# Three gated sequence mixers followed by a grouped mixture of experts

A Trainium2 kernel in Tile, and a series of changes to it. Each change is traced through the code, then its result is given.

The kernel normalises and modulates 256 tokens, runs three sequence mixers whose gated outputs are summed in `mT`, projects that sum into the residual `x1`, and then applies 32 experts in 4 groups before a final normalisation. Most large products split both operands into a high and a low `F32R` part and add three matmuls in PSUM, where four banks of tag `mm` collect a group's expert output and tag `ms` serves short-lived results. Most weights arrive through `raw` tiles of the pools `st` and `pd`; ScalarE and VectorE split them into `hi` and `lo` tiles for TensorE. Each group gathers up to 128 tokens into `XG0` and `XG1` tiles, and a conditional block after group 2 handles members ranked 128 or higher. Semaphores and slots are derived from the tiles each instruction reads and writes, so a tile's slot passes on only after its last reader.

## The inputs

The reference program's inputs, by name, type and shape:

~~~text
x: float32 [1, 256, 2048]
c: float32 [1, 2048]
norm_mix_g: float32 [1, 2048]
norm_moe_g: float32 [1, 2048]
final_g: float32 [2048]
w_ada: float32 [1, 2048, 12288]
b_ada: float32 [1, 12288]
w_in: float32 [1, 2048, 14344]
ml_conv: float32 [1, 4, 2048]
ml_i_bias: float32 [1, 4]
ml_f_bias: float32 [1, 4]
s5_lam_re: float32 [1, 64, 64]
s5_lam_im: float32 [1, 64, 64]
s5_log_dt: float32 [1, 64]
s5_b_re: float32 [1, 64, 64, 16]
s5_b_im: float32 [1, 64, 64, 16]
s5_c_re: float32 [1, 64, 16, 64]
s5_c_im: float32 [1, 64, 16, 64]
s5_d: float32 [1, 1024]
s5_w_glu: float32 [1, 1024, 1024]
p_sb: float32 [1, 1024, 2048]
p_s5: float32 [1, 1024, 2048]
p_ml: float32 [1, 1024, 2048]
w_out: float32 [1, 2048, 2048]
moe_w_group: float32 [1, 2048, 4]
moe_b_group: float32 [1, 4]
moe_w_router: float32 [1, 2048, 32]
moe_b_router: float32 [1, 32]
moe_w1: float32 [1, 32, 2048, 256]
moe_w3: float32 [1, 32, 2048, 256]
moe_w2: float32 [1, 32, 256, 2048]
~~~

## The kernel

This version passes the check below. Parts that the changes do not touch are left out, as marked.

~~~python
import math
from contextlib import ExitStack
import numpy as np
import concourse.bass as bass
import concourse.tile as tile
from concourse import mybir
from concourse._compat import with_exitstack
F32 = mybir.dt.float32
F32R = mybir.dt.float32r
I32 = mybir.dt.int32
AF = mybir.ActivationFunctionType
ALU = mybir.AluOpType
AX = mybir.AxisListType
PSUM = bass.MemoryType.PSUM
P = 128
D = 2048
T = 256
W = 1024
NE = 32
FF = 256
EPS = 1e-6
COL = dict(sbq=0, sbk=1024, sbv=2048, u=3072, mlq=4096, mlk=5120, mlv=6144, mlo=7168, gates=8192,
           g_sb=8200, g_s5=10248, g_ml=12296)
CONST_COLS = 6 * 128 + 2 + 512 + 16 + 12
def const_array():
    p = np.arange(128)[:, None]
    f = np.arange(128)[None, :]
    parts = [
        (p == f), (p < f), (p <= f), (p > f), np.ones((128, 128)), np.broadcast_to(f, (128, 128)),
        (p // 16) % 2 == np.arange(2)[None, :],
        (p[:, :, None] == np.arange(4)[None, :, None]).repeat(128, 2).reshape(128, 512),
        np.broadcast_to(np.eye(4).reshape(1, 16), (128, 16)),
        np.broadcast_to(np.concatenate([np.arange(4), np.arange(8)])[None, :], (128, 12)),
    ]
    return np.ascontiguousarray(np.concatenate([np.asarray(a, np.float32) for a in parts], axis=1))
@with_exitstack
def kernel_body(ctx: ExitStack, tc: tile.TileContext, A, out, dbg=None):
    nc = tc.nc
    dbg = dbg or {}
    def pool(name, **kw):
        return ctx.enter_context(tc.tile_pool(name=name, **kw))
# ... lines 42 to 44 left out
    def psum(tag, name):
        return ps.tile([P, 512], F32, tag=tag, name=name)
    cst = cp.tile([P, CONST_COLS], F32, name="cst")
# ... lines 48 to 59 left out
    eps_t = cp.tile([P, 1], F32, name="eps_t")
    nc.gpsimd.memset(eps_t, EPS)
    def cols4(v):
        return v.rearrange("(j p k) -> p j k", p=P, k=4)
    craw = cp.tile([P, 4, 4], F32, name="craw")
    nc.gpsimd.dma_start(out=craw, in_=cols4(A["c"]))
    ball = cp.tile([P, 24, 4], F32, name="ball")
    nc.gpsimd.dma_start(out=ball, in_=cols4(A["b_ada"]))
    gmix = cp.tile([P, 4, 4], F32, name="gmix")
    nc.gpsimd.dma_start(out=gmix, in_=cols4(A["norm_mix_g"]))
    gmoe = cp.tile([P, 4, 4], F32, name="gmoe")
    nc.gpsimd.dma_start(out=gmoe, in_=cols4(A["norm_moe_g"]))
    ccol = cp.tile([P, 4, 4], F32, name="ccol")
    nc.scalar.activation(ccol, craw, AF.Silu)
    hT = [cp.tile([P, 16, T], F32R, tag=f"H{i}", name=f"hT{i}") for i in range(2)]
    def load_raw(src_ap, shape, name, rp=None, bufs=None):
        raw = (rp or st).tile([P, 2048], F32, tag="raw", bufs=bufs, name=name)
        n = 1
        for s in shape:
            n *= s
        names = "abc"[:len(shape)]
        v = raw[:, :n]
        if len(shape) > 1:
            kw = {names[i]: shape[i] for i in range(len(shape))}
            v = v.rearrange(f"p ({' '.join(names)}) -> p {' '.join(names)}", **kw)
        nc.sync.dma_start(out=v, in_=src_ap)
        return v
    def split(src, shape, name):
        hi = st.tile([P, 1024], F32R, tag="hi", name=name + "h")
        lo = st.tile([P, 1024], F32R, tag="lo", name=name + "l")
        names = "abc"[:len(shape)]
        kw = {names[i]: shape[i] for i in range(len(shape))}
        hv, lv = hi, lo
        if len(shape) > 1:
            pat = f"p ({' '.join(names)}) -> p {' '.join(names)}"
            hv, lv = hi.rearrange(pat, **kw), lo.rearrange(pat, **kw)
        nc.scalar.copy(out=hv, in_=src)
        nc.vector.tensor_tensor(out=lv, in0=src, in1=hv.bitcast(F32), op=ALU.subtract)
        return hv, lv
    def wsplit(src_ap, name):
        raw = load_raw(src_ap, (4, 512), name)
        parts = [split(raw[:, 2 * h:2 * h + 2, :], (2, 512), f"{name}_{h}") for h in range(2)]
        return lambda kk: (parts[kk // 2][0][:, kk % 2], parts[kk // 2][1][:, kk % 2])
    def mm3(o, lhs, rhs, start, stop, **kw):
        nc.tensor.matmul(o, lhsT=lhs[0], rhs=rhs[0], start=start, stop=False, **kw)
        nc.tensor.matmul(o, lhsT=lhs[0], rhs=rhs[1], start=False, stop=False, **kw)
        nc.tensor.matmul(o, lhsT=lhs[1], rhs=rhs[0], start=False, stop=stop, **kw)
    bg = dict(fn=None)
    def tick():
        if bg["fn"] is not None:
            bg["fn"]()
    class ChanChunk:
        def __init__(self, name, src, nk, mov, tag, evac):
            self.name, self.src, self.nj, self.mov, self.tag, self.evac = name, src, nk // 4, mov, tag, evac
# ... lines 114 to 130 left out
        def run(self):
            for j in range(self.nj):
                self.step(j)
    class TokChunk:
        def __init__(self, name, src, nk, mov, tag, evac):
            self.name, self.src, self.nj, self.mov, self.tag, self.evac = name, src, nk // 4, mov, tag, evac
# ... lines 137 to 150 left out
    def rows4(mat, c0):
        return lambda j: mat[512 * j:512 * j + 512, c0:c0 + 512].rearrange("(p k) c -> p k c", k=4)
    def rows_kp(mat, c0):
        return lambda j: mat[512 * j:512 * j + 512, c0:c0 + 512].rearrange("(k p) c -> p k c", p=P)
    def transpose(o, i, n):
        nc.tensor.transpose(o, i, ident[:n, :n])
    def scoped(name, **kw):
        es = ExitStack()
        return es, es.enter_context(tc.tile_pool(name=name, bufs=1, reuse_waits="tile", **kw))
# ... lines 160 to 162 left out
    x_sb = pap.tile([P, 2, D], F32, name="x_sb")
    modc = cp.tile([P, 6, 16], F32, name="modc")
    G1 = cp.tile([P, 16], F32, name="G1")
    def ada_cols(v, acc, ncols, kcols):
        pt = psum("ms", f"adac{v}_{kcols}")
        n = ncols // 128
        for q in range(n):
            blk, kk = divmod(q, 4)
            nc.tensor.matmul(pt[:, q:q + 1], lhsT=acc[:, blk * 512 + kk:(blk + 1) * 512:4], rhs=ones[:, 0:1],
                             start=True, stop=True)
        nc.vector.tensor_tensor(out=modc[:, v, kcols:kcols + n], in0=pt[:, :n],
                                in1=ball[:, 4 * v + kcols // 4:4 * v + (kcols + n) // 4, :], op=ALU.add)
    def ada_first(v, j):
        acc = pbp.tile([P, 1024], F32, tag="acc", bufs=1, name=f"acc{v}_{j}")
# ... lines 177 to 187 left out
    def ada_rest():
        for v in (2, 3, 4, 5):
            for half in range(2):
                acc = pbp.tile([P, 1024], F32, tag="acc", bufs=1, name=f"accr{v}_{half}")
# ... lines 192 to 207 left out
    ss = cp.tile([P, 2], F32, name="ss")
    rstd = cp.tile([P, 2], F32, name="rstd")
    def norm_x():
        nc.scalar.dma_start(out=x_sb, in_=A["x"].rearrange("(t p) d -> p t d", p=P))
        for tt in range(2):
            junk = st.tile([P, D], F32, tag="raw", name=f"junk{tt}")
            nc.scalar.activation(junk, x_sb[:, tt, :], AF.Square, accum_out=ss[:, tt:tt + 1])
        nc.scalar.activation(rstd, ss, AF.Sqrt, bias=eps_t, scale=1.0 / D)
        nc.vector.reciprocal(rstd, rstd)
        for tt in range(2):
            nc.vector.tensor_scalar(x_sb[:, tt, :], x_sb[:, tt, :], rstd[:, tt:tt + 1], None, op0=ALU.mult)
    def hT_block(j):
# ... lines 220 to 222 left out
        h = pap.tile([P, 4, T], F32, tag="htmp", name=f"h{j}")
# ... lines 224 to 239 left out
    def s5_params():
        sp = pap
        n = [0]
        def t32():
            n[0] += 1
            return sp.tile([32, 128], F32, tag=f"s{n[0]}", name=f"s5t{n[0]}")
# ... lines 246 to 248 left out
        ldt = sp.tile([32, 2], F32, name="ldt")
# ... lines 250 to 252 left out
        def v2(t):
            return t.rearrange("p (g q) -> p g q", g=2)
        V = nc.vector
# ... lines 256 to 260 left out
        MAGIC = 12582912.0
        C1, C2 = 6.28125, 1.9350051879882812e-03
        C3 = 2 * math.pi - C1 - C2
        def reduce_sin(dst, arg, pre):
            nn, r = t32(), t32()
            V.tensor_scalar(nn, arg, pre / (2 * math.pi), MAGIC, op0=ALU.mult, op1=ALU.add)
            V.tensor_scalar(nn, nn, MAGIC, None, op0=ALU.subtract)
            V.tensor_scalar(r, arg, pre, None, op0=ALU.mult)
            for c in (C1, C2, C3):
                V.scalar_tensor_tensor(r, nn, -c, r, op0=ALU.mult, op1=ALU.add)
            V.tensor_scalar(r, r, 3.1415925, -3.1415925, op0=ALU.min, op1=ALU.max)
            nc.scalar.activation(dst, r, AF.Sin)
# ... lines 273 to 313 left out
        LR = cp.tile([P, 2, 32], F32, name="LR")
        LI = cp.tile([P, 32], F32, name="LI")
        LIn = cp.tile([P, 32], F32, name="LIn")
        cf = sp.tile([P, 2, 32], F32, name="cf")
# ... lines 318 to 324 left out
        br = sp.tile([P, 32, 16], F32, name="br")
        bi = sp.tile([P, 32, 16], F32, name="bi")
        nc.gpsimd.dma_start(out=br, in_=A["s5_b_re"].rearrange("(j g) p h -> (g p) j h", g=2))
        nc.gpsimd.dma_start(out=bi, in_=A["s5_b_im"].rearrange("(j g) p h -> (g p) j h", g=2))
        bbd = sp.tile([P, 2, 32, 2, 16], F32, name="bbd")
        nc.gpsimd.memset(bbd, 0.0)
        ta = sp.tile([P, 32, 16], F32, name="ta")
        tb = sp.tile([P, 32, 16], F32, name="tb")
        def cb(r):
            return cf[:, r, :, None].to_broadcast([P, 32, 16])
# ... lines 335 to 341 left out
        BT = pbp.tile([P, 8, 2, 128], F32, tag="BT", name="BT")
# ... lines 343 to 351 left out
        CT = pbp.tile([P, 8, 2, 128], F32, tag="CT", name="CT")
        for r, nm in enumerate(("s5_c_re", "s5_c_im")):
            cc = sp.tile([P, 8, 64], F32, tag="cc", name=f"cc{r}")
            nc.gpsimd.dma_start(out=cc, in_=A[nm].rearrange("(u g) h p -> (g h) u p", g=8))
            cx = sp.tile([P, 8, 2, 64], F32, tag="cx", name=f"cx{r}")
# ... lines 357 to 364 left out
        stg = sp.tile([72, 128], F32, name="stg")
# ... lines 366 to 369 left out
        tapd = cp.tile([P, 72], F32, name="tapd")
# ... lines 371 to 373 left out
    def ev_copy(dst, c0, scale=None):
        def f(i, b):
            o = dst[:, c0 + 2 * i:c0 + 2 * i + 2, :]
            if scale is None:
                nc.scalar.copy(out=o, in_=b)
            else:
                nc.scalar.activation(o, b, AF.Copy, scale=scale)
        return f
    def ev_conv(dst, c0, q0):
        def f(i, b):
            for m in range(2):
                ct = 2 * i + m
                o = dst[:, ct, :]
                tap = s5["tap"]
                col = q0 + c0 + ct
                nc.vector.tensor_scalar(o, b[:, m, :], tap[:, 3, col:col + 1], None, op0=ALU.mult)
                for s in range(1, 4):
                    nc.vector.scalar_tensor_tensor(o[:, s:], b[:, m, :T - s], tap[:, 3 - s, col:col + 1],
                                                   o[:, s:], op0=ALU.mult, op1=ALU.add)
            o2 = dst[:, 2 * i:2 * i + 2, :]
            nc.scalar.activation(o2, o2, AF.Silu)
        return f
    def ev_tok(dst):
        def f(tt, b):
            nc.scalar.copy(out=dst[:, tt, :], in_=b)
        return f
    TB = 128
    def s5_run():
        BT, CT, LR, LI, LIn = s5["BT"], s5["CT"], s5["LR"], s5["LI"], s5["LIn"]
        last = cp.tile([P, 2, 32], F32, name="s5last")
        pp = cp.tile([P, 2, 32], F32, name="s5pp")
        qq = cp.tile([P, 2, 32], F32, name="s5qq")
        V = nc.vector
        for tb in range(T // TB):
            t0 = tb * TB
            bu = s5["pool"].tile([P, 2, 32, TB], F32, tag="bu", name=f"bu{tb}")
# ... lines 410 to 423 left out
            for t in range(TB):
                cur = bu[:, :, :, t]
                if t == 0:
                    if tb == 0:
                        continue
                    prev = last
                else:
                    prev = bu[:, :, :, t - 1]
                V.tensor_tensor(out=pp, in0=LR, in1=prev, op=ALU.mult)
# ... lines 433 to 440 left out
            for u4 in range(2):
                pt = psum("ms", f"yc{tb}_{u4}").rearrange("p (u t) -> p u t", u=4)
                for uu in range(4):
                    ut = 4 * u4 + uu
                    for q in range(4):
                        sl = slice(32 * q, 32 * q + 32)
                        for r in range(2):
                            nc.tensor.matmul(pt[sl, uu, :], lhsT=CT[:, ut, r, sl], rhs=bu[:, r, 4 * ut + q, :],
# ... lines 449 to 456 left out
        ygs = [pbp.tile([P, 8, T], F32R, tag=t, name=f"yg{t}") for t in ("BT", "CT")]
# ... lines 458 to 461 left out
    def glu_chunk(c4, ysp):
        def ev(i, b):
            sg = pbp.tile([P, 2, T], F32, tag="sgb", bufs=2, name=f"glu{c4}_{i}")
            nc.scalar.activation(sg, b, AF.Sigmoid)
            c = 4 * c4 + 2 * i
            nc.vector.tensor_tensor(out=sg, in0=sg, in1=u_sb[:, c:c + 2, :], op=ALU.mult)
            nc.scalar.copy(out=ysp[0][:, c:c + 2, :], in_=sg)
            nc.vector.tensor_tensor(out=ysp[1][:, c:c + 2, :], in0=sg, in1=ysp[0][:, c:c + 2, :].bitcast(F32),
                                    op=ALU.subtract)
        ChanChunk(f"glu{c4}", rows_kp(A["s5_w_glu"], 512 * c4), 8, s5["ygs"], "mm", ev).run()
    ml = {}
    p1 = None
    def gates_chunk():
        wif = p1.tile([P, 16, 8], F32, name="wif")
# ... lines 476 to 479 left out
        wh = p1.tile([P, 16, 8], F32R, name="wifh")
        wl = p1.tile([P, 16, 8], F32R, name="wifl")
        nc.scalar.copy(out=wh, in_=wif)
        nc.vector.tensor_tensor(out=wl, in0=wif, in1=wh.bitcast(F32), op=ALU.subtract)
        bias8 = cp.tile([8, 1], F32, name="bias8")
        nc.gpsimd.dma_start(out=bias8[0:4], in_=A["ml_i_bias"].rearrange("(p o) -> p o", o=1))
        nc.gpsimd.dma_start(out=bias8[4:8], in_=A["ml_f_bias"].rearrange("(p o) -> p o", o=1))
        pt = psum("ms", "gif")
        for k in range(16):
            mm3(pt[:8, :T], (wh[:, k, :], wl[:, k, :]), (hT[0][:, k, :], hT[1][:, k, :]), k == 0, k == 15)
        g8 = p1.tile([8, T], F32, name="g8")
        nc.scalar.activation(g8, pt[:8, :T], AF.Identity, bias=bias8)
        f4 = p1.tile([4, T], F32, tag="f4", name="f4")
        nc.gpsimd.dma_start(out=f4, in_=g8[4:8, :])
        i4 = g8[0:4, :]
        V = nc.vector
        e4 = p1.tile([4, T], F32, name="e4")
# ... lines 497 to 500 left out
        on4 = cp.tile([4, T], F32, name="on4")
# ... lines 502 to 506 left out
        M4 = p1.tile([4, T], F32, name="M4")
# ... lines 508 to 514 left out
        acol = p1.tile([P, 2, 4], F32, name="acol")
        V.tensor_copy(out=acol, in_=pa[:, :8].rearrange("p (s h) -> p s h", s=2))
        ml["M4"], ml["em4"], ml["acol"] = M4, em4, acol
    SEG = ((0, 0, 256), (256, 128, 256))
    def mlstm_den(den_ps, h, hh, S):
        for s in range(2):
            o, t0, t1 = SEG[s]
            nc.tensor.matmul(den_ps[:4, t0:t1], lhsT=colsel[:, h, :], rhs=S[:, o:o + t1 - t0],
                             start=(hh == 0 and s == 0), stop=(hh == 1 and s == 1), skip_group_check=True)
    def mlstm_scores(qt, kt, h, hh):
        V = nc.vector
        pm = psum("ms", f"Mb{h}")
        nc.tensor.matmul(pm[:, :T], lhsT=sel4[:, h, :], rhs=ml["M4"], start=True, stop=True)
        E = p1.tile([P, 384], F32, tag="E", bufs=2, name=f"mlE{h}")
        for s in range(2):
# ... lines 530 to 536 left out
        for s in range(2):
            o, t0, t1 = SEG[s]
            for d in range(2):
                nc.tensor.matmul(pk[:, o:o + t1 - t0], lhsT=kt[:, 2 * hh + d, 128 * s:128 * s + 128],
                                 rhs=qt[:, 2 * hh + d, t0:t1], start=(d == 0), stop=(d == 1))
        S = p1.tile([P, 384], F32, tag="mlS", bufs=2, name=f"mlS{h}")
        V.scalar_tensor_tensor(S, pk[:, :384], 256.0 ** -0.5, E, op0=ALU.mult, op1=ALU.mult)
        return S
    def mlstm_out(h, hh, S, v_sb, o_sb, rec4, yd):
        V = nc.vector
        pn = psum("ms", f"num{h}").rearrange("p (v t) -> p v t", v=2)
        for vt in range(2):
            c0 = 256 * hh + 128 * vt
            for s in range(2):
                o, t0, t1 = SEG[s]
                nc.tensor.matmul(pn[:, vt, t0:t1], lhsT=v_sb[:, s, c0:c0 + 128], rhs=S[:, o:o + t1 - t0],
                                 start=(s == 0), stop=(s == 1))
        pr = psum("ms", f"rb{h}")
        nc.tensor.matmul(pr[:, :T], lhsT=sel4[:, h, :], rhs=rec4, start=True, stop=True)
        y = p1.tile([P, 2, T], F32, tag="mly", name=f"mly{h}")
        for vt in range(2):
            V.tensor_tensor(out=y[:, vt, :], in0=o_sb[:, 2 * hh + vt, :], in1=pr[:, :T], op=ALU.mult)
        V.tensor_tensor(out=y, in0=y, in1=pn, op=ALU.mult)
        nc.gpsimd.dma_start(out=yd[:, 2 * h:2 * h + 2, :], in_=y)
    def mlstm_rec(den_ps):
        V = nc.vector
        r4 = p1.tile([4, T], F32, tag="f4", name="r4")
        nc.scalar.activation(r4, den_ps[:4, :T], AF.Abs)
        V.tensor_tensor(out=r4, in0=r4, in1=ml["em4"], op=ALU.max)
        V.reciprocal(r4, r4)
        return r4
    def sb_head(h, hh, qt, kt, v_sb, yd):
        V = nc.vector
        pz = psum("ms", f"z{h}")
        for s in range(2):
            o, t0, t1 = SEG[s]
            nc.tensor.matmul(pz[:, o:o + t1 - t0], lhsT=kt[:, hh, 128 * s:128 * s + 128], rhs=qt[:, hh, t0:t1],
                             start=True, stop=True)
        z = pz[:, :384]
        l = p1.tile([P, 384], F32, tag="E", bufs=2, name=f"sbl{h}")
# ... lines 577 to 579 left out
        sp = p1.tile([P, 384], F32, tag="sbs", bufs=2, name=f"sbs{h}")
# ... lines 581 to 584 left out
        pr = psum("ms", f"rest{h}")
        nc.tensor.matmul(pr[:, 0:256], lhsT=gt, rhs=sp[:, 0:256], start=True, stop=False)
        nc.tensor.matmul(pr[:, 128:256], lhsT=ones, rhs=sp[:, 256:384], start=False, stop=True)
        nc.tensor.matmul(pr[:, 256:384], lhsT=gt, rhs=sp[:, 256:384], start=True, stop=True)
        V.tensor_tensor(out=l, in0=l, in1=pr[:, :384], op=ALU.subtract)
        nc.scalar.activation(l, l, AF.Exp)
        for o in (0, 256):
            V.tensor_tensor(out=l[:, o:o + 128], in0=l[:, o:o + 128], in1=lt, op=ALU.mult)
        py = psum("ms", f"sy{h}")
        for s in range(2):
            o, t0, t1 = SEG[s]
            nc.tensor.matmul(py[:, t0:t1], lhsT=v_sb[:, s, 128 * hh:128 * hh + 128], rhs=l[:, o:o + t1 - t0],
                             start=(s == 0), stop=(s == 1))
        y = p1.tile([P, T], F32, tag="sby", bufs=2, name=f"sby{h}")
        nc.scalar.copy(out=y, in_=py[:, :T])
        nc.gpsimd.dma_start(out=yd[:, h, :], in_=y)
    w_in = A["w_in"]
    u_sb = pbp.tile([P, 8, T], F32, tag="u", name="u_sb")
    s5g = s5_params()
    mlq0 = {}
    def qk_tile(nm, i):
        mlq0[nm, i] = p1.tile([P, 4, T], F32, tag=f"{nm[-1]}{i}", name=f"{nm}{i}")
        return mlq0[nm, i]
# ... lines 608 to 627 left out
    def step_bg():
        if todo:
            todo.pop(0)()
        rate["a"] += rate["s5"]
        rate["b"] += rate["ada"]
        if rate["a"] >= 1:
            rate["a"] -= 1
            next(s5r, None)
        if rate["b"] >= 1:
            rate["b"] -= 1
            next(adag, None)
    bg["fn"] = step_bg
    def ev_sig(dst):
        def f(i, b):
            nc.scalar.activation(dst[:, 2 * i:2 * i + 2, :], b, AF.Sigmoid)
        return f
    ymld = dr.tile([P, 8, T], F32, name="ymld")
    ysbd = dr.tile([P, 8, T], F32, name="ysbd")
    gates_chunk()
    for i in range(2):
# ... lines 648 to 651 left out
        SS = [mlstm_scores(mq, mk, 2 * i + hh, hh) for hh in range(2)]
        mv = p1.tile([P, 2, 512], F32, tag=f"v{i}", name=f"mlv{i}")
        TokChunk(f"mlv{i}", rows4(w_in, COL["mlv"] + 512 * i), 16, hT, "mm", ev_tok(mv)).run()
        den = psum("ms", f"den{i}")
        for hh in range(2):
            mlstm_den(den, 2 * i + hh, hh, SS[hh])
        rec4 = mlstm_rec(den)
        mo = p1.tile([P, 4, T], F32, tag=f"o{i}", name=f"mlo{i}")
        ChanChunk(f"mlo{i}", rows4(w_in, COL["mlo"] + 512 * i), 16, hT, "mm", ev_sig(mo)).run()
        for hh in range(2):
            mlstm_out(2 * i + hh, hh, SS[hh], mv, mo, rec4, ymld)
    for i in range(2):
        sq, sk = qk_tile("sbq", i), qk_tile("sbk", i)
        for nm, t, sc in (("sbq", sq, 128.0 ** -0.5), ("sbk", sk, None)):
            ChanChunk(f"{nm}{i}", rows4(w_in, COL[nm] + 512 * i), 16, hT, "mm", ev_copy(t, 0, sc)).run()
        sv = p1.tile([P, 2, 512], F32, tag=f"v{i}", name=f"sbv{i}")
        TokChunk(f"sbv{i}", rows4(w_in, COL["sbv"] + 512 * i), 16, hT, "mm", ev_tok(sv)).run()
        for hh in range(4):
            todo.append(lambda h=4 * i + hh, hh=hh, sq=sq, sk=sk, sv=sv: sb_head(h, hh, sq, sk, sv, ysbd))
            if i == 0:
                todo.extend([lambda: None] * 2)
    pz = {}
    def open_p2():
        p1s.close()
        pz["s"], pz["p"] = scoped("p2")
        pz["mT"] = pz["p"].tile([P, 16, T], F32, name="mT")
    def ytiles(nm):
        return [pz["p"].tile([P, 8, T], F32R, tag=f"Y{i}", bufs=2, name=f"{nm}{i}") for i in range(2)]
    def yload(nm, yd):
        y = ytiles(nm)
        raw = load_raw(yd, (8, T), nm + "r")
        nc.scalar.copy(out=y[0], in_=raw)
        nc.vector.tensor_tensor(out=y[1], in0=raw, in1=y[0].bitcast(F32), op=ALU.subtract)
        return y
    def branch(bi, g, pmat, mk, late):
        ysp = None if late else mk()
        for c4 in range(4):
            sgs = []
            def ev_g(i, b, c4=c4, sgs=sgs):
                sg = pbp.tile([P, 2, T], F32, tag="sgb", bufs=2, name=f"sg{g}{c4}{i}")
                nc.scalar.activation(sg, b, AF.Sigmoid)
                sgs.append(sg)
            def ev_p(i, b, c4=c4, sgs=sgs):
                c = 4 * c4 + 2 * i
                sg = sgs[i]
                mt = pz["mT"][:, c:c + 2, :]
                if bi == 0:
                    nc.vector.tensor_tensor(out=mt, in0=sg, in1=b, op=ALU.mult)
                else:
                    nc.vector.tensor_tensor(out=sg, in0=sg, in1=b, op=ALU.mult)
                    nc.vector.tensor_tensor(out=mt, in0=mt, in1=sg, op=ALU.add)
            ChanChunk(f"{g}{c4}", rows4(w_in, COL[g] + 512 * c4), 16, hT, "mm", ev_g).run()
            if ysp is None:
                while todo:
                    todo.pop(0)()
                open_p2()
                ysp = mk()
            ChanChunk(f"p{g}{c4}", rows_kp(A[pmat], 512 * c4), 8, ysp, "mm", ev_p).run()
    branch(0, "g_ml", "p_ml", lambda: yload("yml", ymld), True)
    branch(1, "g_sb", "p_sb", lambda: yload("ysb", ysbd), False)
    for _ in s5r:
        pass
    rate["s5"], rate["ada"] = 0.0, 1.0
    def ys5():
        y = ytiles("ys5")
        for c4 in range(2):
            glu_chunk(c4, y)
        return y
    branch(2, "g_s5", "p_s5", ys5, False)
    for _ in adag:
        pass
    bg["fn"] = None
    p2s, p2, mT = pz["s"], pz["p"], pz["mT"]
    mh = [cp.tile([P, 16, T], F32R, tag=f"H{i}", name=f"mh{i}") for i in range(2)]
    for c4 in range(4):
        sl = slice(4 * c4, 4 * c4 + 4)
        nc.scalar.copy(out=mh[0][:, sl, :], in_=mT[:, sl, :])
        nc.vector.tensor_tensor(out=mh[1][:, sl, :], in0=mT[:, sl, :], in1=mh[0][:, sl, :].bitcast(F32),
# ... lines 730 to 733 left out
    V = nc.vector
    pd = pool("pd", bufs=1, reuse_waits="tile")
    x1 = pd.tile([P, 2, D], F32, name="x1")
    nc.sync.dma_start(out=x1, in_=A["x"].rearrange("(t p) d -> p t d", p=P))
    grow = dr.tile([2, D], F32, name="grow")
    def gate_row(i, v):
        nc.gpsimd.dma_start(out=grow[i].rearrange("(j q k) -> q j k", q=P, k=4),
                            in_=modc[:, v, :].rearrange("p (j k) -> p j k", k=4))
        dst = pd.tile([P, D], F32, tag="gb", name=f"gb{v}")
        nc.gpsimd.dma_start(out=dst, in_=grow[i].rearrange("(o c) -> o c", o=1).to_broadcast([P, D]))
        return dst
    gb1 = gate_row(0, 2)
    wr = pd.tile([P, 16, 36], F32, name="wr")
    for nm, n, o in (("moe_w_group", 4, 0), ("moe_w_router", 32, 4)):
        wt = pd.tile([P, 4, 4 * n], F32, tag="jk", bufs=2, name=f"{nm}_t")
        nc.gpsimd.dma_start(out=wt, in_=A[nm].rearrange("(j p k) c -> p j (k c)", p=P, k=4))
        nc.gpsimd.tensor_copy(out=wr[:, :, o:o + n], in_=wt.rearrange("p j (k c) -> p (j k) c", k=4))
    rb = pd.tile([1, 36], F32, name="rb")
    nc.gpsimd.dma_start(out=rb[:, 0:4], in_=A["moe_b_group"].rearrange("(o c) -> o c", o=1))
    nc.gpsimd.dma_start(out=rb[:, 4:36], in_=A["moe_b_router"].rearrange("(o c) -> o c", o=1))
    G2 = cp.tile([P, 16], F32, name="G2")
    V.scalar_tensor_tensor(G2, modc[:, 4, :], 1.0, gmoe.rearrange("p j k -> p (j k)"), op0=ALU.add, op1=ALU.mult)
    wg = pd.tile([P, 16, 36], F32, name="wg")
    V.tensor_tensor(out=wg, in0=wr, in1=G2[:, :, None].to_broadcast([P, 16, 36]), op=ALU.mult)
    ssp = cp.tile([P, 2, 4], F32, name="ssp")
    L2 = pd.tile([P, 36], F32, name="L2")
    def shift_logits():
        pt = psum("ms", "l2r")
        for k in range(16):
            nc.tensor.matmul(pt[:1, :36], lhsT=modc[:, 3, k:k + 1], rhs=wr[:, k, :], start=(k == 0), stop=(k == 15))
        row = pd.tile([1, 36], F32, name="l2row")
        V.tensor_tensor(out=row, in0=pt[:1, :36], in1=rb, op=ALU.add)
        pt = psum("ms", "l2b")
        nc.tensor.matmul(pt[:, :36], lhsT=ones[0:1, :], rhs=row, start=True, stop=True)
        V.tensor_copy(out=L2, in_=pt[:, :36])
    L1 = pd.tile([P, 2, 36], F32, name="L1")
    def ev_out(c4):
        def f(tt, b):
            sl = slice(512 * c4, 512 * c4 + 512)
            tmp = pd.tile([P, 512], F32, tag="jk", bufs=2, name=f"ot{c4}{tt}")
            V.tensor_tensor(out=tmp, in0=b, in1=gb1[:, sl], op=ALU.mult)
            V.tensor_tensor(out=x1[:, tt, sl], in0=x1[:, tt, sl], in1=tmp, op=ALU.add)
            sq = pd.tile([P, 512], F32, tag="sq", name=f"sq1_{c4}{tt}")
            nc.scalar.activation(sq, x1[:, tt, sl], AF.Square, accum_out=ssp[:, tt, c4:c4 + 1])
            pt = psum("ms", f"x1T{c4}{tt}").rearrange("p (k t) -> p k t", k=4)
            for kk in range(4):
                transpose(pt[:, kk, :], x1[:, tt, 512 * c4 + kk:512 * c4 + 512:4], P)
            xt = pd.tile([P, 4, 128], F32, tag="x1T", bufs=2, name=f"x1Ts{c4}{tt}")
            V.tensor_copy(out=xt, in_=pt)
            pt = psum("ms", f"logits{c4}{tt}")
            for kk in range(4):
                nc.tensor.matmul(pt[:, :36], lhsT=xt[:, kk, :], rhs=wg[:, 4 * c4 + kk, :], start=(kk == 0),
                                 stop=(kk == 3))
            if c4 == 0:
                V.tensor_copy(out=L1[:, tt, :], in_=pt[:, :36])
            else:
                V.tensor_tensor(out=L1[:, tt, :], in0=L1[:, tt, :], in1=pt[:, :36], op=ALU.add)
            if c4 == 0 and tt == 1:
                shift_logits()
        return f
    for c4 in range(4):
        TokChunk(f"wo{c4}", rows_kp(A["w_out"], 512 * c4), 16, mh, "mm", ev_out(c4)).run()
    def rstd_of(ssparts, nm):
        r = cp.tile([P, 2], F32, name=nm)
        V.tensor_reduce(out=r, in_=ssparts, axis=AX.X, op=ALU.add)
        nc.scalar.activation(r, r, AF.Sqrt, bias=eps_t, scale=1.0 / D)
        V.reciprocal(r, r)
        return r
    r2 = rstd_of(ssp, "r2")
    gb2 = gate_row(1, 5)
    def sm(shape, nm):
        return pd.tile(shape, F32, name=nm)
    lg = sm([P, 2, 36], "lg")
    for tt in range(2):
        V.scalar_tensor_tensor(lg[:, tt, :], L1[:, tt, :], r2[:, tt:tt + 1], L2, op0=ALU.mult,
                               op1=ALU.add)
    G = lg[:, :, 0:4]
    E = lg[:, :, 4:36].rearrange("p t (g e) -> p t g e", g=4)
    def first_max(src, n, iot, nm):
        mx = sm([P, 2], nm + "mx")
        V.tensor_reduce(out=mx, in_=src, axis=AX.X, op=ALU.max)
        oh = sm([P, 2, n], nm + "oh")
        mn = sm([P, 2], nm + "mn")
        V.tensor_tensor(out=oh, in0=src, in1=mx[:, :, None].to_broadcast([P, 2, n]), op=ALU.is_equal)
        V.scalar_tensor_tensor(oh, oh, -100.0, iot[:, None, :].to_broadcast([P, 2, n]), op0=ALU.mult, op1=ALU.add)
        V.tensor_reduce(out=mn, in_=oh, axis=AX.X, op=ALU.min)
        V.tensor_tensor(out=oh, in0=oh, in1=mn[:, :, None].to_broadcast([P, 2, n]), op=ALU.is_equal)
        return mx, oh
    gm, oh = first_max(G, 4, iota4, "g")
    prk = psum("ms", "rank")
    nc.tensor.matmul(prk[:, 0:4], lhsT=lt, rhs=oh[:, 0, :], start=True, stop=True)
    nc.tensor.matmul(prk[:, 4:8], lhsT=ones, rhs=oh[:, 0, :], start=True, stop=False)
    nc.tensor.matmul(prk[:, 4:8], lhsT=lt, rhs=oh[:, 1, :], start=False, stop=True)
    xs = [cp.tile([P, 2, D], F32R, tag=f"H{i}", name=f"xs{i}") for i in range(2)]
    def xs_piece(tt, c):
        sl = slice(1024 * c, 1024 * c + 1024)
        nc.scalar.activation(xs[0][:, tt, sl], x1[:, tt, sl], AF.Copy, scale=r2[:, tt:tt + 1])
        V.scalar_tensor_tensor(xs[1][:, tt, sl], x1[:, tt, sl], r2[:, tt:tt + 1], xs[0][:, tt, sl].bitcast(F32),
                               op0=ALU.mult, op1=ALU.subtract)
    xs_piece(0, 0)
# ... lines 834 to 837 left out
    sel = pd.tile([P, 2, 4, 128], F32R, name="sel")
    def sel_group(g):
        for tt in range(2):
            V.tensor_scalar(sel[:, tt, g, :], iota, rank[:, tt:tt + 1], oh[:, tt, g:g + 1], op0=ALU.is_equal,
                            op1=ALU.mult)
# ... lines 843 to 846 left out
    def gather(g):
        XG = [pd.tile([P, 16, P], F32R, tag=f"XG{i}", bufs=2, name=f"XG{i}_{g}") for i in range(2)]
        for j in range(4):
            pt = psum("ms", f"xg{g}{j}").rearrange("p (k s) -> p k s", k=4)
            for kk in range(4):
                for i in range(2):
                    for tt in range(2):
                        nc.tensor.matmul(pt[:, kk, :], lhsT=xs[i][:, tt, 512 * j + kk:512 * j + 512:4],
                                         rhs=sel[:, tt, g, :], start=(i == 0 and tt == 0),
                                         stop=(i == 1 and tt == 1))
            h = pd.tile([P, 4, P], F32, tag="x1T", bufs=2, name=f"hg{g}{j}")
            for kk in range(4):
                k = 4 * j + kk
                if kk % 2 == 0:
                    nc.scalar.activation(h[:, kk, :], pt[:, kk, :], AF.Identity, bias=modc[:, 3, k:k + 1],
                                         scale=G2[:, k:k + 1])
                else:
                    V.tensor_scalar(h[:, kk, :], pt[:, kk, :], G2[:, k:k + 1], modc[:, 3, k:k + 1], op0=ALU.mult,
                                    op1=ALU.add)
# ... lines 866 to 869 left out
    XG = gather(0)
# ... lines 871 to 897 left out
    gg = pd.tile([P, 4, 8], F32, name="gg")
    def slot_gates(g):
        pg = psum("ms", f"gg{g}")
        for tt in range(2):
            nc.tensor.matmul(pg[:, :8], lhsT=sel[:, tt, g, :].bitcast(F32), rhs=within[:, tt, :],
                             start=(tt == 0), stop=(tt == 1))
        V.tensor_copy(out=gg[:, g, :], in_=pg[:, :8])
    def sel_T(g):
        pt = psum("ms", f"selT{g}")
        for tt in range(2):
            transpose(pt[:, 128 * tt:128 * tt + 128], sel[:, tt, g, :].bitcast(F32), P)
        o = pd.tile([P, T], F32R, tag="selT", bufs=2, name=f"selTs{g}")
        nc.scalar.copy(out=o, in_=pt[:, :T])
        return o
# ... lines 912 to 917 left out
    big = pd.tile([1, 4], F32, name="big")
    cnt2 = pd.tile([1, 2], F32, name="cnt2")
# ... lines 920 to 923 left out
    cnti = pd.tile([1, 2], I32, name="cnti")
    V.tensor_copy(out=cnti, in_=cnt2)
    nraw = [0]
    def moe_raw(name):
        nraw[0] += 1
        rp = st if nraw[0] % 5 in (0, 2, 4) else pd
        return rp.tile([P, 2048], F32, tag="raw", bufs=3 if rp is st else 2, name=name)
    def moe_w13(e, j):
        raw = moe_raw(f"w13_{e}_{j}").rearrange("p (w k f) -> p w k f", w=2, k=4)
        for wi, nm in enumerate(("moe_w1", "moe_w3")):
            nc.sync.dma_start(out=raw[:, wi], in_=A[nm][e, 512 * j:512 * j + 512, :]
                              .rearrange("(p k) f -> p k f", k=4))
        parts = [split(raw[:, :, 2 * h:2 * h + 2, :].rearrange("p w k f -> p k w f"), (2, 2, 256),
                       f"w13_{e}_{j}_{h}") for h in range(2)]
        def get(kk):
            return tuple(parts[kk // 2][i][:, kk % 2].rearrange("p w f -> p (w f)") for i in range(2))
        return get
    def expert_in(e, XG):
        g, el = divmod(e, 8)
        ph = psum("ms", f"h{e}")
        for j in range(4):
            w = moe_w13(e, j)
            for kk in range(4):
                k = 4 * j + kk
                mm3(ph, (XG[0][:, k, :], XG[1][:, k, :]), w(kk), k == 0, k == 15)
        s1 = pd.tile([P, FF], F32, tag="s1", bufs=2, name=f"s1_{e}")
        nc.scalar.activation(s1, ph[:, :FF], AF.Silu)
# ... lines 951 to 954 left out
        hh = [pd.tile([P, 2, 128], F32R, tag=f"hh{i}", bufs=2, name=f"hh{i}_{e}") for i in range(2)]
        pv = pt[:, :256].rearrange("p (f s) -> p f s", f=2)
        nc.scalar.copy(out=hh[0], in_=pv)
        V.tensor_tensor(out=hh[1], in0=pv, in1=hh[0].bitcast(F32), op=ALU.subtract)
        return hh
    def expert_out(e, hh, py):
        el = e % 8
        w = []
        for f in range(2):
            raw = moe_raw(f"w2_{e}_{f}")
            nc.sync.dma_start(out=raw, in_=A["moe_w2"][e, 128 * f:128 * f + 128, :])
            w.append(raw)
        for f in range(2):
            for half in range(2):
                wh, wl = split(w[f][:, 1024 * half:1024 * half + 1024], (1024,), f"w2s_{e}_{f}_{half}")
                for c in range(2):
                    sl = slice(512 * c, 512 * c + 512)
                    mm3(py[2 * half + c], (hh[0][:, f], hh[1][:, f]), (wh[:, sl], wl[:, sl]),
                        el == 0 and f == 0, el == 7 and f == 1)
    def last_out(e, hh, py):
        w = []
        for half in range(2):
            raw = moe_raw(f"w2_{e}_{half}").rearrange("p (f c) -> p f c", f=2)
            nc.sync.dma_start(out=raw, in_=A["moe_w2"][e, :, 1024 * half:1024 * half + 1024]
                              .rearrange("(f p) c -> p f c", p=P))
            w.append(raw)
        for c in range(4):
            sl = slice(512 * (c % 2), 512 * (c % 2) + 512)
            wh, wl = split(w[c // 2][:, :, sl], (2, 512), f"w2s_{e}_{c}")
            for f in range(2):
                mm3(py[c], (hh[0][:, f], hh[1][:, f]), (wh[:, f], wl[:, f]), False, f == 1)
    def evac(yh, g, py, c):
        sl = slice(512 * c, 512 * c + 512)
        t = pd.tile([P, 512], F32, tag="jk", bufs=2, name=f"yt{g}_{c}")
        V.tensor_tensor(out=t, in0=py[c], in1=gb2[:, sl], op=ALU.mult)
        nc.scalar.copy(out=yh[0][:, sl], in_=t)
        V.tensor_tensor(out=yh[1][:, sl], in0=t, in1=yh[0][:, sl].bitcast(F32), op=ALU.subtract)
    def combine(lhs, rhs, nm, c, after=None):
        sl = slice(512 * c, 512 * c + 512)
        for tt in range(2):
            pt = psum("ms", f"sc{nm}{tt}{c}")
            for i, r in enumerate(rhs):
                nc.tensor.matmul(pt, lhsT=lhs[:, 128 * tt:128 * tt + 128], rhs=r[:, sl],
                                 start=(i == 0), stop=(i == len(rhs) - 1))
            V.tensor_tensor(out=x1[:, tt, sl], in0=x1[:, tt, sl], in1=pt, op=ALU.add)
            if after is not None:
                after(c, tt, sl)
    def overflow():
        load = dict(min_val=0, skip_runtime_bounds_check_because="counted in the kernel")
        _, (nmax,) = nc.values_load_multi_w_load_instructions(cnti[0:1, 0:1], max_val=T, **load)
        with tc.If(nmax > 128):
            _, (e0,) = nc.values_load_multi_w_load_instructions(cnti[0:1, 1:2], engines=[mybir.EngineType.SP],
                                                                max_val=24, **load)
            rk2 = pd.tile([P, 2], F32, name="rk2")
            V.tensor_scalar(rk2, rank, 128.0, None, op0=ALU.subtract)
            so = pd.tile([P, 2, 128], F32R, tag="x1T", bufs=2, name="so")
            for tt in range(2):
                V.tensor_scalar(so[:, tt, :], iota, rk2[:, tt:tt + 1], None, op0=ALU.is_equal)
            soT = pd.tile([P, T], F32, tag="x1T", bufs=2, name="soT")
# ... lines 1014 to 1017 left out
            go = pd.tile([P, 8], F32, name="go")
# ... lines 1019 to 1023 left out
            xo = pd.tile([P, 16, P], F32, tag="XG0", bufs=2, name="xo")
            for k in range(16):
                c0 = 512 * (k // 4) + k % 4
                pt = psum("ms", f"xo{k}")
                for i in range(2):
                    for tt in range(2):
                        nc.tensor.matmul(pt[:, :128], lhsT=xs[i][:, tt, c0:c0 + 509:4], rhs=so[:, tt, :],
                                         start=(i == 0 and tt == 0), stop=(i == 1 and tt == 1))
                nc.scalar.activation(xo[:, k, :], pt[:, :128], AF.Identity, bias=modc[:, 3, k:k + 1],
                                     scale=G2[:, k:k + 1])
            py2 = [psum("mm", f"yo{c}") for c in range(4)]
            for el in range(8):
                ph = psum("ms", f"ho{el}")
                for j in range(4):
                    raw = st.tile([P, 2048], F32, tag="raw", name=f"o13_{el}_{j}")
                    rv = raw.rearrange("p (w k f) -> p w k f", w=2, k=4)
                    for wi, nm in enumerate(("moe_w1", "moe_w3")):
                        nc.sync.dma_start(out=rv[:, wi], in_=A[nm][bass.ds(e0 + el, 1), 512 * j:512 * j + 512, :]
# ... lines 1042 to 1045 left out
                s1 = pd.tile([P, FF], F32, tag="s1", bufs=2, name=f"so1_{el}")
# ... lines 1047 to 1051 left out
                ho = pd.tile([P, 2, P], F32, tag="hh0", bufs=2, name=f"ho_{el}")
                nc.scalar.copy(out=ho, in_=pt[:, :T].rearrange("p (f s) -> p f s", f=2))
                for f in range(2):
                    raw = st.tile([P, 2048], F32, tag="raw", name=f"o2_{el}_{f}")
                    nc.sync.dma_start(out=raw, in_=A["moe_w2"][bass.ds(e0 + el, 1), 128 * f:128 * f + 128, :]
                                      .rearrange("o p n -> p (o n)"))
                    for c in range(4):
                        nc.tensor.matmul(py2[c], lhsT=ho[:, f, :], rhs=raw[:, 512 * c:512 * c + 512],
                                         start=(el == 0 and f == 0), stop=(el == 7 and f == 1))
            yo = pd.tile([P, D], F32, tag="XG1", bufs=2, name="yo")
            for c in range(4):
                V.tensor_tensor(out=yo[:, 512 * c:512 * c + 512], in0=py2[c], in1=gb2[:, 512 * c:512 * c + 512],
                                op=ALU.mult)
            for c in range(4):
                combine(soT, [yo], "o", c)
    pend = None
    for g in range(4):
        py = [psum("mm", f"y{g}_{c}") for c in range(4)]
        cur, XGn = XG, None
        for el in range(8):
            e = 8 * g + el
            hh = expert_in(e, cur)
            (last_out if e == NE - 1 else expert_out)(e, hh, py)
            if el == 0 and pend is not None:
                sT = sel_T(g - 1)
                for c in range(4):
                    combine(sT, pend, str(g - 1), c)
            if el == 4 and g < 3:
                slot_gates(g + 1)
                XG = gather(g + 1)
        if g < 3:
            pend = [pd.tile([P, D], F32R, tag=f"Y{i}", name=f"yh{i}_{g}") for i in range(2)]
            for c in range(4):
                evac(pend, g, py, c)
        if g == 2:
            overflow()
    sT = sel_T(3)
    fg = pd.tile([P, D], F32, tag="XG0", bufs=2, name="fg")
    nc.gpsimd.dma_start(out=fg, in_=A["final_g"].rearrange("(o c) -> o c", o=1).to_broadcast([P, D]))
    ss3 = cp.tile([P, 2, 4], F32, name="ss3")
    def square(c, tt, sl):
        sq = pd.tile([P, 512], F32, tag="sq", name=f"sq{tt}{c}")
        nc.scalar.activation(sq, x1[:, tt, sl], AF.Square, accum_out=ss3[:, tt, c:c + 1])
    pend = [pd.tile([P, D], F32R, tag=f"Y{i}", name=f"yh{i}_3") for i in range(2)]
    for c in range(4):
        evac(pend, 3, py, c)
        combine(sT, pend, "3", c, square)
    r3 = rstd_of(ss3, "r3")
    for tt in range(2):
        for h in range(2):
            sl = slice(1024 * h, 1024 * h + 1024)
            V.scalar_tensor_tensor(x1[:, tt, sl], x1[:, tt, sl], r3[:, tt:tt + 1], fg[:, sl], op0=ALU.mult,
                                   op1=ALU.mult)
            nc.sync.dma_start(out=out[128 * tt:128 * tt + 128, sl], in_=x1[:, tt, sl])
_SHAPES = dict(
    x=(T, D), c=(D,), norm_mix_g=(D,), norm_moe_g=(D,), final_g=(D,), w_ada=(D, 6 * D), b_ada=(6 * D,),
# ... lines 1108 to 1112 left out
def kernel(**inputs):
    import concourse.bacc as bacc
    from concourse.bass_utils import run_bass_kernel_spmd
    nc = bacc.Bacc("TRN2", target_bir_lowering=False, num_devices=1)
    arrays, args = {}, {}
    for name, shape in list(_SHAPES.items()) + [("consts", (P, CONST_COLS))]:
        a = const_array() if name == "consts" else np.ascontiguousarray(inputs[name]).reshape(shape)
        arrays[f"in_{name}_dram"] = a
        args[name] = nc.dram_tensor(f"in_{name}_dram", a.shape, mybir.dt.from_np(a.dtype),
                                    kind="ExternalInput").ap()
    out = nc.dram_tensor("out_0_dram", (T, D), F32, kind="ExternalOutput").ap()
# ... lines 1124 to 1128 left out
~~~

## The check

Each version is built for the chip and then run in the instruction-level simulator with its race detector on. The run must end, and the outputs must be finite and agree with the reference within bounds. A version can fail by a data race (a PSUM bank conflict among them), a semaphore race, a deadlock, NaN or inf, wrong values, a read of memory that it has not written, or a refusal by the build. The simulator fills memory that was never written with NaN and refuses most reads of bytes that still belong to an earlier tile. Tile gives a tile its slot at its first write; tiles of one tag take their slots in the order in which the code first writes them, while other ready work may be reordered; a deadlock over slots is found when the kernel is built.

## Change 1, to the kernel above

~~~diff
--- before.py
+++ after.py
@@ -1058,7 +1058,7 @@
                     for c in range(4):
                         nc.tensor.matmul(py2[c], lhsT=ho[:, f, :], rhs=raw[:, 512 * c:512 * c + 512],
                                          start=(el == 0 and f == 0), stop=(el == 7 and f == 1))
-            yo = pd.tile([P, D], F32, tag="XG1", bufs=2, name="yo")
+            yo = pd.tile([P, D], F32, tag="XG0", bufs=2, name="yo")
             for c in range(4):
                 V.tensor_tensor(out=yo[:, 512 * c:512 * c + 512], in0=py2[c], in1=gb2[:, 512 * c:512 * c + 512],
                                 op=ALU.mult)
@@ -1083,8 +1083,6 @@
             pend = [pd.tile([P, D], F32R, tag=f"Y{i}", name=f"yh{i}_{g}") for i in range(2)]
             for c in range(4):
                 evac(pend, g, py, c)
-        if g == 2:
-            overflow()
     sT = sel_T(3)
     fg = pd.tile([P, D], F32, tag="XG0", bufs=2, name="fg")
     nc.gpsimd.dma_start(out=fg, in_=A["final_g"].rearrange("(o c) -> o c", o=1).to_broadcast([P, D]))
@@ -1095,6 +1093,8 @@
     pend = [pd.tile([P, D], F32R, tag=f"Y{i}", name=f"yh{i}_3") for i in range(2)]
     for c in range(4):
         evac(pend, 3, py, c)
+    overflow()
+    for c in range(4):
         combine(sT, pend, "3", c, square)
     r3 = rstd_of(ss3, "r3")
     for tt in range(2):
~~~

The change moves the `overflow()` call from the end of group 2 to between the last `evac` and the last `combine` calls, and gives `yo` the tag `XG0` instead of `XG1`. Two things are to be checked: whether `fg`, `xo` and `yo` can all be placed in the two `XG0` slots, and whether the banks `py2` takes under `mm` are free of group 3's `py` by then.

`fg` has tag `XG0` and is filled by a `nc.gpsimd.dma_start` above the new `overflow()` call; its only reader is the `V.scalar_tensor_tensor` in the last loop. Under `with tc.If(nmax > 128):` two more tiles carry that tag, `xo` and now `yo`. The conditional is scheduled as one unit, so both slots of `bufs=2` must be free before it starts. First writes of a tag follow code order, so `fg` takes its slot ahead of `xo`, and only one slot is left.

Group 3's `py` is last read by `evac(pend, 3, py, c)`. All four calls stand above `overflow()` and use nothing from the block, so the `mm` banks do come free for `py2`.

The reader of `fg` needs `r3`, hence `ss3`, which `square` fills inside `combine(sT, pend, "3", c, square)`. That call adds to the `x1` columns which the block's `combine(soT, [yo], "o", c)` updates first. The block waits for the slot of `fg`, that slot for the last loop, the loop for `r3`, and `r3` for the block. None can move, and the build stops.

Verdict: it deadlocks.

Result: the version deadlocked.

~~~text
DeadlockException: Deadlock detected!
Tile xo_17261 (needed by I-17242, BassTileConditionalBlock from kernel.py::1005) is waiting for a slot of tag 'XG0' of pool 'pd' (bufs=2); only 1 of that tag's slots is held (by fg_17214), but this control-flow block can't start until as many are free as its body uses.
If the tiles on a line above must be live at the same time, raise bufs= for their tag or give some of them another tag.
  line 1124, in kernel: with tile.TileContext(nc) as tc:
~~~

## Change 2, to the kernel above

~~~diff
--- before.py
+++ after.py
@@ -1058,7 +1058,7 @@
                     for c in range(4):
                         nc.tensor.matmul(py2[c], lhsT=ho[:, f, :], rhs=raw[:, 512 * c:512 * c + 512],
                                          start=(el == 0 and f == 0), stop=(el == 7 and f == 1))
-            yo = pd.tile([P, D], F32, tag="XG1", bufs=2, name="yo")
+            yo = pd.tile([P, D], F32, tag="XG0", bufs=2, name="yo")
             for c in range(4):
                 V.tensor_tensor(out=yo[:, 512 * c:512 * c + 512], in0=py2[c], in1=gb2[:, 512 * c:512 * c + 512],
                                 op=ALU.mult)
~~~

The change gives the overflow result `yo` the tag `XG0` in place of `XG1`, so it shares two slots with `xo` and the gathered `XG0` tiles. Two things are to be checked: whether `xo` has had its last read before `yo` is first written and so can yield its slot, and whether the `XG0` tile gathered for group 3 keeps its slot until its experts have read it.

`xo` and `yo` both stand under `with tc.If(nmax > 128):`, and both now have tag `XG0` with `bufs=2`. The conditional is scheduled as one unit and needs the slots of its body before it starts. A last read of `xo` inside the body therefore cannot supply `yo`: two free slots are needed at the start.

`gather(g + 1)` runs at `el == 4` of group 2, so group 3's `XG0` tile is written before `overflow()`. Its readers are the `mm3(ph, ...)` calls of experts 24 to 31, all below the block. It keeps its slot, as it must, and one slot is free against two needed.

Those experts cannot go first. Each earlier expert makes 6 `moe_raw` calls, so `w13_24_0` is call 145, and 145 % 5 = 0 puts it in `st`, behind the block's `o13_` and `o2_` tiles of the same `raw` tag. Calls 146 and 148 fill both `raw` slots of `pd`, but their `hi` and `lo` splits come behind those of `w13_24_0`. The block waits for the experts and the experts for the block.

Verdict: it deadlocks.

Result: the version deadlocked.

~~~text
DeadlockException: Deadlock detected!
Tile xo_16018 (needed by I-15999, BassTileConditionalBlock from kernel.py::1005) is waiting for a slot of tag 'XG0' of pool 'pd' (bufs=2); only 1 of that tag's slots is held (by XG0_3_15435), but this control-flow block can't start until as many are free as its body uses.
Tile w13_25_0_16729 (needed by I-16730, InstDMACopy from kernel.py::934) is waiting for a slot of tag 'raw' of pool 'pd' (bufs=2); all of that tag's slots are held by w13_24_1_16568, w13_24_3_16614.
If the tiles on a line above must be live at the same time, raise bufs= for their tag or give some of them another tag.
  line 1124, in kernel: with tile.TileContext(nc) as tc:
~~~

## Change 3, to the kernel above

~~~diff
--- before.py
+++ after.py
@@ -977,12 +977,11 @@
             raw = moe_raw(f"w2_{e}_{half}").rearrange("p (f c) -> p f c", f=2)
             nc.sync.dma_start(out=raw, in_=A["moe_w2"][e, :, 1024 * half:1024 * half + 1024]
                               .rearrange("(f p) c -> p f c", p=P))
-            w.append(raw)
-        for c in range(4):
-            sl = slice(512 * (c % 2), 512 * (c % 2) + 512)
-            wh, wl = split(w[c // 2][:, :, sl], (2, 512), f"w2s_{e}_{c}")
-            for f in range(2):
-                mm3(py[c], (hh[0][:, f], hh[1][:, f]), (wh[:, f], wl[:, f]), False, f == 1)
+            for c in (2 * half, 2 * half + 1):
+                sl = slice(512 * (c % 2), 512 * (c % 2) + 512)
+                wh, wl = split(raw[:, :, sl], (2, 512), f"w2s_{e}_{c}")
+                for f in range(2):
+                    mm3(py[c], (hh[0][:, f], hh[1][:, f]), (wh[:, f], wl[:, f]), False, f == 1)
     def evac(yh, g, py, c):
         sl = slice(512 * c, 512 * c + 512)
         t = pd.tile([P, 512], F32, tag="jk", bufs=2, name=f"yt{g}_{c}")
~~~

The change merges the two loops of `last_out`, so that each half of `moe_w2` is split and multiplied right after its load is issued. Two things are to be checked: whether each `py[c]` still receives both `f` products from the right columns of its own half, and whether the `raw`, `hi` and `lo` slots can be handed on in the new order of first writes.

With `half` 0 the inner loop takes `c` 0 and 1, with `half` 1 it takes 2 and 3, which is the pairing `c // 2` gave. The load starts at column `1024 * half` and `sl` at `512 * (c % 2)`, together column 512·c. Each `py[c]` gets `f` 0 and 1 with `start` False, so it adds to the sum that expert 24 started, and `stop` falls on `f == 1`. The products and their columns are right.

Thirty-one experts make 186 `moe_raw` calls and expert 31's inputs four more, so the two halves are calls 191 and 192. These give 1 and 2 modulo 5: the first lies in `pd`, the second in `st`. Neither follows the other in a `raw` tag, so both orders stay as they were. Their slots come from tiles of expert 30 and of `moe_w13(31, j)`, whose splits stand earlier in the code.

`hi` and `lo` are still first written for `c` 0, 1, 2, 3, and each pair is released by its own 6 matmuls. No slot waits for a later tile.

Verdict: it passes the check.

Result: the version passed the check.

## Change 4, to the kernel above

~~~diff
--- before.py
+++ after.py
@@ -766,7 +766,7 @@
         pt = psum("ms", "l2b")
         nc.tensor.matmul(pt[:, :36], lhsT=ones[0:1, :], rhs=row, start=True, stop=True)
         V.tensor_copy(out=L2, in_=pt[:, :36])
-    L1 = pd.tile([P, 2, 36], F32, name="L1")
+    lps = {}
     def ev_out(c4):
         def f(tt, b):
             sl = slice(512 * c4, 512 * c4 + 512)
@@ -775,19 +775,17 @@
             V.tensor_tensor(out=x1[:, tt, sl], in0=x1[:, tt, sl], in1=tmp, op=ALU.add)
             sq = pd.tile([P, 512], F32, tag="sq", name=f"sq1_{c4}{tt}")
             nc.scalar.activation(sq, x1[:, tt, sl], AF.Square, accum_out=ssp[:, tt, c4:c4 + 1])
+            if c4 == 0 and tt == 0:
+                lps["b"] = psum("ms", "logits")
             pt = psum("ms", f"x1T{c4}{tt}").rearrange("p (k t) -> p k t", k=4)
             for kk in range(4):
                 transpose(pt[:, kk, :], x1[:, tt, 512 * c4 + kk:512 * c4 + 512:4], P)
             xt = pd.tile([P, 4, 128], F32, tag="x1T", bufs=2, name=f"x1Ts{c4}{tt}")
             V.tensor_copy(out=xt, in_=pt)
-            pt = psum("ms", f"logits{c4}{tt}")
             for kk in range(4):
-                nc.tensor.matmul(pt[:, :36], lhsT=xt[:, kk, :], rhs=wg[:, 4 * c4 + kk, :], start=(kk == 0),
-                                 stop=(kk == 3))
-            if c4 == 0:
-                V.tensor_copy(out=L1[:, tt, :], in_=pt[:, :36])
-            else:
-                V.tensor_tensor(out=L1[:, tt, :], in0=L1[:, tt, :], in1=pt[:, :36], op=ALU.add)
+                nc.tensor.matmul(lps["b"][:, 36 * tt:36 * tt + 36], lhsT=xt[:, kk, :], rhs=wg[:, 4 * c4 + kk, :],
+                                 start=(c4 == 0 and kk == 0 and tt == 0), stop=(c4 == 3 and kk == 3),
+                                 skip_group_check=True)
             if c4 == 0 and tt == 1:
                 shift_logits()
         return f
@@ -805,7 +803,7 @@
         return pd.tile(shape, F32, name=nm)
     lg = sm([P, 2, 36], "lg")
     for tt in range(2):
-        V.scalar_tensor_tensor(lg[:, tt, :], L1[:, tt, :], r2[:, tt:tt + 1], L2, op0=ALU.mult,
+        V.scalar_tensor_tensor(lg[:, tt, :], lps["b"][:, 36 * tt:36 * tt + 36], r2[:, tt:tt + 1], L2, op0=ALU.mult,
                                op1=ALU.add)
     G = lg[:, :, 0:4]
     E = lg[:, :, 4:36].rearrange("p t (g e) -> p t g e", g=4)
~~~

The change drops `L1` and accumulates the router logits of both token tiles over all `c4` in one PSUM tile, `lps["b"]`. Two things are to be checked: whether the single `start` makes the first matmul into each 36-column range overwrite and every later one add, and whether the remaining `ms` slots serve all other `psum("ms", ...)` tiles while `lps["b"]` is held until `lg` is computed.

`lps["b"]` is stored by the call with `c4` and `tt` both 0, and that call's `kk == 0` matmul is the only one into this tile with `start`. It writes columns 0 to 35 on 128 partitions, which are four quadrants. The Trainium skill, "PSUM — Partial Sum Buffer", states that such a matmul clears the written-bits of the whole 2 KiB bank on those quadrants, and that a matmul without it overwrites where the bit is clear and adds where it is set. Columns 36 to 71 are therefore overwritten by the first matmul for `tt` 1, and the other 15 for each range add. Accesses to one bank of one tile keep code order, and the other `psum` tiles are full banks of 512 fp32 whose `start` cannot reach these bits.

`mlstm_out` holds `pn` while `pr` is written and read, so `ms` has at least two slots. With one held by `lps["b"]`, the other passes through the `x1T` tiles, `l2r` and `l2b`. Each is emptied by a VectorE instruction that needs no later `ms` tile. `lg` reads `lps["b"]` before `prk` is written, so nothing waits in a circle.

Verdict: it passes the check.

Result: the version passed the check.

## Change 5, on top of change 4

~~~diff
--- before.py
+++ after.py
@@ -1056,7 +1056,7 @@
                     for c in range(4):
                         nc.tensor.matmul(py2[c], lhsT=ho[:, f, :], rhs=raw[:, 512 * c:512 * c + 512],
                                          start=(el == 0 and f == 0), stop=(el == 7 and f == 1))
-            yo = pd.tile([P, D], F32, tag="XG1", bufs=2, name="yo")
+            yo = pd.tile([P, D], F32, tag="XG0", bufs=2, name="yo")
             for c in range(4):
                 V.tensor_tensor(out=yo[:, 512 * c:512 * c + 512], in0=py2[c], in1=gb2[:, 512 * c:512 * c + 512],
                                 op=ALU.mult)
~~~

The change moves the overflow result `yo` from tag `XG1` to tag `XG0`, which `xo`, the gathered `XG0` tiles and later `fg` also use. Two things are to be checked: whether `yo` can take an `XG0` slot while group 3's gathered tile still holds one, and whether every matmul that reads `xo` is finished before `yo` is written over its bytes.

The body of `with tc.If(nmax > 128):` now writes two tiles of tag `XG0`, `xo` and `yo`, and that tag has `bufs=2`. The body is scheduled as a discrete unit, so it starts only with both slots free. Group 3's `XG0` tile was written by `gather(g + 1)` at `el == 4` of group 2, above `overflow()`, and is read by `expert_in` for experts 24 to 31, below it. One slot is free and two are needed.

Overwriting `xo` is not the danger: with two slots for two tiles, `yo` would have bytes of its own.

The held slot must be released by the experts. Expert 24 begins with `moe_raw` call 24 · 6 + 1 = 145, and 145 % 5 = 0 selects `st`. There the block's `o13_` and `o2_` tiles are earlier in tag `raw`, so `w13_24_0` waits for the block. Calls 146 and 148 occupy the two `raw` slots of `pd`, yet their `hi` and `lo` tiles follow those of `w13_24_0`, so call 151 finds no slot either. Experts wait for the block, the block for their `XG0` slot.

Verdict: it deadlocks.

Result: the version deadlocked.

~~~text
DeadlockException: Deadlock detected!
Tile xo_16002 (needed by I-15983, BassTileConditionalBlock from kernel.py::1003) is waiting for a slot of tag 'XG0' of pool 'pd' (bufs=2); only 1 of that tag's slots is held (by XG0_3_15419), but this control-flow block can't start until as many are free as its body uses.
Tile w13_25_0_16713 (needed by I-16714, InstDMACopy from kernel.py::932) is waiting for a slot of tag 'raw' of pool 'pd' (bufs=2); all of that tag's slots are held by w13_24_1_16552, w13_24_3_16598.
If the tiles on a line above must be live at the same time, raise bufs= for their tag or give some of them another tag.
  line 1122, in kernel: with tile.TileContext(nc) as tc:
~~~
